# A change to a kernel

A Trainium2 kernel in raw Bass. Each change is traced through the code before it is run; then its result is given, and at the end why.

## The inputs

From the reference program:

~~~python
D_MODEL = 1024
BATCH = 1
SEQ = 512
DEPTH = 2
PLE_DIM = 256
HEAD_DIM = 64
DA_HEADS = 4
DA_V = 2 * HEAD_DIM
DA_QK = DA_HEADS * 2 * HEAD_DIM
DA_WIDTH = DA_HEADS * DA_V
MLA_HEADS = 8
MLA_NOPE = 64
MLA_ROPE = 32
MLA_V = 64
MLA_Q_RANK = 256
MLA_KV_RANK = 128
MLA_WIDTH = MLA_HEADS * MLA_V
SW_HEADS = 8
SW_KV_HEADS = 2
SW_GROUP = SW_HEADS // SW_KV_HEADS
SW_WINDOW = 128
SW_WIDTH = SW_HEADS * HEAD_DIM
N_BRANCHES = 3
REL_BUCKETS = 32
REL_MAX_DIST = 128
BIAS_HEADS = DA_HEADS + SW_HEADS
Q_BLOCK = 128
ROPE_THETA = 10000.0
EPS = 1e-6
NEG = -1e30
IN_SIZES = (DA_QK, DA_QK, DA_WIDTH, DA_WIDTH,
            MLA_Q_RANK, MLA_KV_RANK, MLA_ROPE, MLA_WIDTH,
            SW_HEADS * HEAD_DIM, SW_KV_HEADS * HEAD_DIM, SW_KV_HEADS * HEAD_DIM, SW_WIDTH,
            N_BRANCHES * D_MODEL)
IN_TOTAL = sum(IN_SIZES)
N_A_LAYERS = DEPTH // 2
N_B_LAYERS = DEPTH - N_A_LAYERS
RMS_EPS = 1e-6
RET_HEADS = D_MODEL // 256
RET_QK_DIM = D_MODEL // RET_HEADS
RET_CHUNK = 128
def setup_inputs(seed=0):
    out = dict(first_inputs(seed))
    for name, value in second_inputs(seed + 1).items():
        if name != "x":
            out[name + "_2"] = value
    return out
def setup_inputs(seed=0):
    import zlib
    import numpy as np
    out = dict(_drawn_inputs(seed))
    spreads = {}
    factors = {'mla_q_norm': 3.226,
     'sw_sinks': 3.552,
     'ret_gn_gain_2': 4.827,
     'kv_norm_2': 5.278,
     'norm_mix_post_2': 4.051,
     'norm_ffn_pre_2': 3.164,
     'norm_ffn_post_2': 4.727,
     'ffn_conv_b_2': 4.657}
    for name, (base, spread) in spreads.items():
        noise = np.random.default_rng([zlib.crc32(name.encode()), seed]).standard_normal(out[name].shape)
        drawn = base * np.exp(spread * noise) if base else spread * noise
        out[name] = __import__('jax').numpy.asarray(drawn.astype(out[name].dtype))
    for name, factor in factors.items():
        out[name] = (out[name] * factor).astype(out[name].dtype)
    return out
~~~

## The kernel

This version passes the check below. Parts that the changes do not touch are left out, as marked.

~~~python
import math
from contextlib import ExitStack, contextmanager
import numpy as np
import concourse.bass as bass
from concourse import mybir
F32 = mybir.dt.float32
F32R = mybir.dt.float32r
I32 = mybir.dt.int32
ALU = mybir.AluOpType
ACT = mybir.ActivationFunctionType
P = 128
SEQ = 512
QT = SEQ // P
D = 1024
KT = D // P
DEPTH = 2
HEAD = 64
ROPE = 32
# ... lines 19 to 29 left out
LBANKS = 4
S0, TURN, OUTB = 4, 6, 7
# ... lines 32 to 48 left out
for _l in range(DEPTH):
# ... lines 50 to 54 left out
SEMAPHORES = (
# ... lines 56 to 63 left out
    "v_turned", "v_token", "z_ready", "gate_in", "gate", "swapped", "rotated", "y_copied", "centred",
# ... lines 65 to 68 left out
CREDITS = {"chunk_done": RING, "lo_done": RING, "evicted": LBANKS, "scored": 2, "turned": 4,
           "pt_copied": 1, "pv_done": 2, "o_used": 1, "sum_used": 1}
# ... lines 71 to 85 stand in the diff
    def add(self, name, n):
        self.up(name, n)
        return n
    def one(self, name):
        return self.add(name, 1)
    def at(self, name, plus=0):
# ... lines 92 to 100 stand in the diff
        if n > 2:
            outer = dict(self.base)
            for s in per:
                self.k[s] = 0
            with self.eng.Fori(1, n - 1) as i:
                for s, v in per.items():
                    self.base[s] = outer.get(s, 0) + before.get(s, 0) + i * v if v else outer.get(s, 0) + before.get(s, 0)
# ... lines 108 to 117 left out
def constants():
# ... lines 119 to 139 left out
    ret = (1.0 / (10000.0 ** np.linspace(0.0, 1.0, P, dtype=np.float64))).astype(f)
# ... lines 141 to 158 left out
def two_stacks_kernel(nc, d, out):
    scratch = nc.dram_tensor("bias_vectors", (2, BHEADS, RV), F32, kind="Internal").ap()
    copies = nc.dram_tensor("bias_copies", (BHEADS, P, RV), F32, kind="Internal").ap()
    with ExitStack() as ctx:
        sems = {n: ctx.enter_context(nc.semaphore(n)) for n in SEMAPHORES}
# ... lines 164 to 166 left out
        X = sb("x_res", [P, KT, SEQ])
        HH = sb("h_hi", [P, KT, SEQ], F32R)
        HL = sb("h_lo", [P, KT, SEQ], F32R)
# ... lines 170 to 176 left out
        RSTD = sb("rstd", [P, SEQ])
# ... lines 178 to 186 left out
        def at(name, shape, offset, dt=F32):
            size = int(np.prod(shape[1:])) * 4
            assert offset + size <= arena_bytes, (name, offset + size, arena_bytes)
            return nc.alloc_sbuf_tensor_at(name, shape, dt, offset=base + offset)
        T1 = SEQ * 4
# ... lines 192 to 194 left out
        SQ1 = at("sq1", [P, KT, SEQ], KT * T1)
# ... lines 196 to 200 left out
        PL = at("ple_lo", [P, 2, SEQ], o + 4 * T1, F32R)
        QNH = at("qn_hi", [P, 2, SEQ], o, F32R)
        QNL = at("qn_lo", [P, 2, SEQ], o + 2 * T1, F32R)
        KNH = at("kvn_hi", [P, 1, SEQ], o + 4 * T1, F32R)
        KNL = at("kvn_lo", [P, 1, SEQ], o + 5 * T1, F32R)
# ... lines 206 to 246 left out
        SQ2 = at("sq2", [P, KT, SEQ], 0)
# ... lines 248 to 251 left out
        H2H = at("h2_hi", [P, KT, SEQ], 8 * T1, F32R)
        H2L = at("h2_lo", [P, KT, SEQ], 16 * T1, F32R)
# ... lines 254 to 258 left out
        DC = at("dil_cos", [P, SEQ], 49 * T1)
# ... lines 260 to 265 stand in the diff
        def sm(c, n=1):
            return SM[:, c:c + n]
        def gain(name, k=0):
            c = GAINS[name] + k
            return G[:, c:c + 1]
        banks = [ctx.enter_context(nc.psum_tensor(f"bank{b}", [P, SEQ], F32)) for b in range(8)]
# ... lines 272 to 309 left out
                pool.dma_start(dst, src).then_inc(sems["stage_loads"], t.add("stage_loads", 16))
# ... lines 311 to 339 left out
        def run(e):
            def stage(name, f, *args):
                assert STAGES[e.stage] == name
                e.stage += 1
                if e.stage > 1:
                    e.begin_stage()
                f(*args)
                e.end()
                for s in ("stage_pe", "stage_act", "stage_dve"):
                    if s != e.mine:
# ... lines 350 to 356 stand in the diff
                stage(f"sw{l}", e.attention, "sw", l)
                stage(f"gate{l}", e.gates, l)
# ... lines 359 to 375 stand in the diff
        def key_blocks(kind, i):
            n = min(i + 1, 2) if kind == "sw" else i + 1
            return i + 1 - n, n
        DAUX, DSCORES = 2, (3, 4, 5)
        def dil_bank(par, x):
            return (par + x) % 2
# ... lines 382 to 384 left out
        MLA_TILES = ((1, 0, 1, 2), (2, 0, 2, 3), (2, 1, 2, 3), (3, 0, 2, 4), (3, 1, 2, 4), (0, 0, 2, 4), (0, 1, 2, 4),
                     (1, 0, 1, 4))
        @block.tensor
        def _(pe):
            t = Tally(pe)
            class Programs:
                mine, stage = "stage_pe", 0
# ... lines 392 to 397 left out
                def setup(self):
# ... lines 399 to 403 left out
                    pe.wait_ge(sems["operand"], t.at("operand"))
# ... lines 405 to 421 left out
                    t.c += 1
# ... lines 423 to 432 stand in the diff
                    if k == 0:
                        self.bank_free(of)
                        self.begin()
                    ins = self.products(bank, k, 8, HH, HL, k, k == 0, k == KT - 1)
                    if k == KT - 1:
                        self.finish(ins)
                def sums(self, bank, n, src, name="squared"):
                    for k in range(n):
                        t.up(name)
# ... lines 442 to 448 stand in the diff
                def turn_v(self, src, bank=TURN):
                    for b in range(QT):
# ... lines 451 to 458 stand in the diff
                    t.up("operand")
                    self.sums(OUTB, 2, lambda k: SS[k][:])
                    self.sums(S0, 1, lambda k: SS[2][:])
                def attention(self, kind, l):
# ... lines 463 to 497 left out
                    def mla_tile(n):
                        bank, k, of_k, of = MLA_TILES[n]
                        hi, lo = (KNH, KNL) if of_k == 1 else (QNH, QNL)
# ... lines 501 to 548 left out
                                    pe.wait_ge(sems["v_token"], t.at("v_token"))
# ... lines 550 to 568 left out
                                        pe.wait_ge(sems["v_token"], t.at("v_token"))
# ... lines 570 to 594 left out
                def linear(self, parts, hi, lo, m, src=None):
                    if src is not None:
                        t.up("operand", KT)
                    def body(it):
                        for j in range(2):
                            self.bank_free(2)
                            for c in range(parts):
                                self.begin()
                                n = WIDTH[t.c]
                                for k in range(n):
                                    if src is not None and isinstance(it, int) and it + j == 0:
                                        pe.wait_ge(sems["operand"], t.at("operand", k + 1 - KT))
                                    ins = self.products(j, k, n, hi, lo, c * n + k, c + k == 0, c == parts - 1 and k == n - 1)
                                self.finish(ins)
# ... lines 609 to 635 stand in the diff
                            if j:
                                pe.wait_ge(sems["v_token"], t.at("v_token"))
# ... lines 638 to 641 left out
                        for kt in range(QT):
                            if kt >= 2:
                                t.up("operand")
                                pe.wait_ge(sems["operand"], t.at("operand"))
# ... lines 646 to 651 left out
                        pe.wait_ge(sems["operand"], t.at("operand"))
                        pe.wait_ge(sems["v_token"], t.at("v_token"))
# ... lines 654 to 661 left out
                        for j in range(4):
                            self.whole(j)
# ... lines 664 to 666 left out
                        ins.then_inc(sems["small"], t.one("small"))
# ... lines 668 to 679 stand in the diff
                    def post(x, begun):
                        if x % 3 < 2:
                            t.up("operand")
                            pe.wait_ge(sems["operand"], t.at("operand"))
                            if x % 3 == 0:
                                pe.wait_ge(sems["v_token"], t.at("v_token"))
                            else:
                                pe.wait_ge(sems["rotated"], t.at("rotated"))
                            pe.matmul(banks[DAUX][:], PERM[:], (TA, TB)[x % 3][:], start=True, stop=True).then_inc(sems["swapped"], t.one("swapped"))
                            t.up("rotated")
                        else:
                            pe.wait_ge(sems["evicted"], t.at("evicted", LBANKS - begun))
# ... lines 692 to 725 left out
                    def pair(par, more):
                        nxt = 1 - par
                        for u in range(len(UNITS)):
# ... lines 729 to 739 left out
                            for g, ks in enumerate((range(3, 5), range(5, 7), range(7, 8))):
                                t_group(u, g)
                                if more:
                                    tiles_of(nxt, u + 1, ks)
                            pv_unit(par, u)
# ... lines 745 to 752 stand in the diff
                    s_unit(0, 0)
                    def body(it):
                        pair(0, True)
                        pair(1, not isinstance(it, int) or it < KT // 2 - 1)
# ... lines 757 to 761 left out
        def _(act):
            t = Tally(act)
            def hi_part():
# ... lines 765 to 771 left out
                act.copy(WH[slot][:, 0:n], RAW[slot][:, 0:n]).then_inc(sems["hi_done"], t.one("hi_done"))
                t.c += 1
            def std():
                t.up("var_ready")
                act.wait_ge(sems["var_ready"], t.at("var_ready"))
                act.activation(VAR[:], VAR[:], ACT.Sqrt).then_inc(sems["std_ready"], t.one("std_ready"))
            def squares(n, src, dst):
                for k in range(n):
                    act.activation(dst(k), src(k), ACT.Square).then_inc(sems["squared"], t.one("squared"))
            class Programs:
                mine, stage = "stage_act", 0
# ... lines 783 to 788 left out
                def setup(self):
# ... lines 790 to 799 left out
                    t.up("operand", 2)
                    act.wait_ge(sems["operand"], t.at("operand"))
                    act.dma_start(scratch[0], RVF[:]).then_inc(sems["scratch"], t.add("scratch", 16))
                    act.dma_start(scratch[1], RVW[:]).then_inc(sems["scratch"], t.add("scratch", 16))
# ... lines 804 to 811 stand in the diff
                def v_out(self, dst, bank=TURN):
                    t.up("v_turned")
# ... lines 814 to 821 stand in the diff
                    squares(3, lambda k: LQ[:, k, :], lambda k: SS[k][:])
                    std()
                    std()
                def attention(self, kind, l):
# ... lines 826 to 832 left out
                    def c_unit(n_unit, i):
# ... lines 834 to 838 left out
                        act.copy(PT[n_unit % 2][:, 0:n * P], banks[TURN][:, 0:n * P]).then_inc(sems["pt_copied"], t.one("pt_copied"))
                    def start():
# ... lines 841 to 844 left out
                        act.activation(TC[:], (NZ if kind == "mla" else TC)[:], ACT.Silu).then_inc(sems["gate"], t.one("gate"))
# ... lines 846 to 881 left out
                def gates(self, l):
                    def body(it):
                        for j in range(6):
# ... lines 885 to 888 left out
                            act.activation(T_[:], T_[:], ACT.Sigmoid).then_inc(sems["gate"], t.one("gate"))
                    t.turns(4, body)
                def linear(self, parts, hi, lo, m, src=None):
                    if src is not None:
                        for k in range(KT):
                            act.copy(hi[:, k, :], src[:, k, :]).then_inc(sems["operand_hi"], t.one("operand_hi"))
                    def body(it):
                        for j in range(2 * parts):
# ... lines 897 to 902 stand in the diff
                            t.up("chunk_done")
                            act.wait_ge(sems["chunk_done"], t.at("chunk_done", CREDITS["chunk_done"]))
                            act.activation((TA, TB)[j][:], banks[2 * j][:], ACT.Sigmoid).then_inc(sems["gate"], t.one("gate"))
                    t.k["chunk_done"] = t.c - 1
# ... lines 907 to 924 stand in the diff
                        for e in range(4):
                            t.up("small")
                            act.wait_ge(sems["small"], t.at("small"))
                            act.copy(RY[:, e, :], banks[TURN + e % 2][:]).then_inc(sems["y_copied"], t.one("y_copied"))
# ... lines 929 to 936 left out
                        for e in range(4):
# ... lines 938 to 940 left out
                            act.activation(T_[:], T_[:], ACT.Silu).then_inc(sems["gate"], t.one("gate"))
                    t.turns(RET_HEADS, body)
                def dilated(self):
# ... lines 944 to 948 left out
                    def c_unit(u):
                        i, m = UNITS[u]
                        for g in range(3):
# ... lines 952 to 956 left out
                            act.copy(DPT[g][:, 0:n * P], banks[TURN][:, 0:n * P]).then_inc(sems["pt_copied"], t.one("pt_copied"))
                        t.up("pv_done")
                    def pair(par, more):
                        nxt = 1 - par
                        for u in range(len(UNITS)):
# ... lines 962 to 965 left out
                            if u == 0:
                                self.v_out(DVT[par][:, 2], DAUX)
# ... lines 968 to 971 left out
# ... lines 972 to 979 stand in the diff
                    def body(it):
                        pair(0, True)
                        pair(1, not isinstance(it, int) or it < KT // 2 - 1)
# ... lines 983 to 987 left out
        def _(dve):
            t = Tally(dve)
            def lo_part():
# ... lines 991 to 995 left out
                dve.tensor_tensor(WL[slot][:, 0:n], RAW[slot][:, 0:n], WH[slot][:, 0:n].bitcast(F32), ALU.subtract).then_inc(sems["lo_done"], t.one("lo_done"))
# ... lines 997 to 1006 left out
                dve.tensor_copy(hi, src).then_inc(sems["dve_step"], t.one("dve_step"))
                dve.wait_ge(sems["dve_step"], t.at("dve_step"))
                dve.tensor_tensor(lo, src, hi.bitcast(F32), ALU.subtract).then_inc(sems["dve_step"], t.one("dve_step"))
                dve.wait_ge(sems["dve_step"], t.at("dve_step"))
            def rstd(bank, n, dst=RSTD):
                t.up("summed")
                dve.wait_ge(sems["summed"], t.at("summed"))
                dve.tensor_scalar(VAR[:], banks[bank][:], 1.0 / n, EPS, ALU.mult, ALU.add).then_inc(sems["var_ready"], t.one("var_ready"))
                t.up("std_ready")
                dve.wait_ge(sems["std_ready"], t.at("std_ready"))
                dve.reciprocal(dst[:], VAR[:]).then_inc(sems["dve_step"], t.one("dve_step"))
                dve.wait_ge(sems["dve_step"], t.at("dve_step"))
            class Programs:
                mine, stage = "stage_dve", 0
# ... lines 1021 to 1026 left out
                def setup(self):
                    for n, c in (("lo_done", RING), ("evicted", LBANKS), ("scored", 2), ("o_used", 1), ("sum_used", 1)):
                        dve.sem_inc(sems[n], c)
                    dve.memset(ONES[:], 1.0).then_inc(sems["dve_step"], t.one("dve_step"))
                    dve.wait_ge(sems["dve_step"], t.at("dve_step"))
# ... lines 1032 to 1034 left out
                    dve.memset(TAB[BUCKETS:BUCKETS + 1, :], 1.0).then_inc(sems["operand"], t.one("operand"))
                    dve.wait_ge(sems["operand"], t.at("operand"))
                    dve.tensor_copy(ANG[:], POSI[:]).then_inc(sems["dve_step"], t.one("dve_step"))
                    dve.wait_ge(sems["dve_step"], t.at("dve_step"))
                    dve.tensor_scalar(ANG[:], ANG[:], COLS[:, 0:1], None, ALU.mult).then_inc(sems["dve_step"], t.one("dve_step"))
                    dve.wait_ge(sems["dve_step"], t.at("dve_step"))
                    dve.tensor_scalar(TC[:], ANG[:], 1.0 / (2 * math.pi), None, ALU.mult).then_inc(sems["dve_step"], t.one("dve_step"))
                    dve.wait_ge(sems["dve_step"], t.at("dve_step"))
                    dve.tensor_scalar(TC[:], TC[:], MAGIC, None, ALU.add).then_inc(sems["dve_step"], t.one("dve_step"))
                    dve.wait_ge(sems["dve_step"], t.at("dve_step"))
                    dve.tensor_scalar(TC[:], TC[:], -MAGIC, None, ALU.add).then_inc(sems["dve_step"], t.one("dve_step"))
                    dve.wait_ge(sems["dve_step"], t.at("dve_step"))
                    for part in (TWO_PI_A, TWO_PI_B, TWO_PI_C):
                        dve.scalar_tensor_tensor(ANG[:], TC[:], -part, ANG[:], ALU.mult, ALU.add).then_inc(sems["dve_step"], t.one("dve_step"))
                        dve.wait_ge(sems["dve_step"], t.at("dve_step"))
                    dve.tensor_scalar(TB[:], ANG[:], math.pi / 2, None, ALU.add).then_inc(sems["dve_step"], t.one("dve_step"))
                    dve.wait_ge(sems["dve_step"], t.at("dve_step"))
                    dve.tensor_scalar(TC[:], TB[:], math.pi, -2 * math.pi, ALU.is_gt, ALU.mult).then_inc(sems["dve_step"], t.one("dve_step"))
                    dve.wait_ge(sems["dve_step"], t.at("dve_step"))
                    dve.tensor_tensor(TB[:], TB[:], TC[:], ALU.add).then_inc(sems["dve_step"], t.one("dve_step"))
                    dve.wait_ge(sems["dve_step"], t.at("dve_step"))
                    dve.tensor_scalar(TB[:], TB[:], 3.1415925, -3.1415925, ALU.min, ALU.max).then_inc(sems["dve_step"], t.one("dve_step"))
                    dve.wait_ge(sems["dve_step"], t.at("dve_step"))
# ... lines 1058 to 1060 left out
                    dve.tensor_scalar(SIN[:], SIN[:], COLS[:, 1:2], None, ALU.mult).then_inc(sems["dve_step"], t.one("dve_step"))
                    dve.wait_ge(sems["dve_step"], t.at("dve_step"))
# ... lines 1063 to 1069 left out
                                ins.then_inc(sems["dve_step"], t.one("dve_step"))
                                dve.wait_ge(sems["dve_step"], t.at("dve_step"))
                    t.up("std_ready")
                    dve.wait_ge(sems["std_ready"], t.at("std_ready"))
                    for l in range(DEPTH):
                        dve.tensor_tensor(sm(LAMC + l), sm(DEN + 2 * l + 1), sm(DEN + 2 * l), ALU.subtract).then_inc(sems["dve_step"], t.one("dve_step"))
                        dve.wait_ge(sems["dve_step"], t.at("dve_step"))
                        dve.tensor_scalar(sm(LAMC + l), sm(LAMC + l), -LAM_INIT[l], None, ALU.add).then_inc(sems["dve_step"], t.one("dve_step"))
                        dve.wait_ge(sems["dve_step"], t.at("dve_step"))
                        dve.tensor_scalar(sm(SUBG + l), gain(f"subln{l}"), 1.0 - LAM_INIT[l], None, ALU.mult).then_inc(sems["dve_step"], t.one("dve_step"))
                        dve.wait_ge(sems["dve_step"], t.at("dve_step"))
                    t.up("small")
                    dve.wait_ge(sems["small"], t.at("small"))
                    for n, dst in enumerate((RVF, RVW)):
                        dve.tensor_copy(dst[:, 0:RV // 2], banks[2 * n][0:BHEADS, 0:RV // 2]).then_inc(sems["dve_step"], t.one("dve_step"))
# ... lines 1085 to 1099 stand in the diff
                        dve.scalar_tensor_tensor(m[:, k, :], m[:, k, :], gain(g, k), RSTD[:], ALU.mult, ALU.mult).then_inc(sems["dve_step"], t.one("dve_step"))
                    dve.wait_ge(sems["dve_step"], t.at("dve_step"))
# ... lines 1102 to 1109 stand in the diff
                    dve.tensor_tensor(TA[:], TA[:], COS[:], ALU.mult).then_inc(sems["dve_step"], t.one("dve_step"))
                    dve.wait_ge(sems["dve_step"], t.at("dve_step"))
                    dve.tensor_tensor(TB[:], TB[:], SIN[:], ALU.mult).then_inc(sems["dve_step"], t.one("dve_step"))
                    dve.wait_ge(sems["dve_step"], t.at("dve_step"))
                    dve.tensor_tensor(KR[:], TA[:], TB[:], ALU.add).then_inc(sems["operand"], t.one("operand"))
                    dve.wait_ge(sems["operand"], t.at("operand"))
                    rstd(OUTB, 2 * P, RSTD2)
                    for k in range(2):
                        dve.scalar_tensor_tensor(TA[:], LQ[:, k, :], gain(f"mlaq{l}", k), RSTD2[:], ALU.mult, ALU.mult).then_inc(sems["dve_step"], t.one("dve_step"))
                        dve.wait_ge(sems["dve_step"], t.at("dve_step"))
                        split(QNH[:, k, :], QNL[:, k, :], TA[:])
                    rstd(S0, P, RSTD2)
                    dve.scalar_tensor_tensor(TA[:], LQ[:, 2, :], gain(f"mlakv{l}"), RSTD2[:], ALU.mult, ALU.mult).then_inc(sems["dve_step"], t.one("dve_step"))
                    dve.wait_ge(sems["dve_step"], t.at("dve_step"))
                    split(KNH[:, 0, :], KNL[:, 0, :], TA[:])
                    t.up("stage_loads", 128)
                    dve.wait_ge(sems["stage_loads"], t.at("stage_loads"))
# ... lines 1127 to 1129 left out
                def attention(self, kind, l):
                    scale = float((HEAD + ROPE) ** -0.5) if kind == "mla" else float(HEAD ** -0.5)
# ... lines 1132 to 1150 left out
                        dve.tensor_tensor_reduce(SS[u % 4][:, 0:w], banks[S0 + m][:, 0:w], bias, 1.0, LOWEST, ALU.add, ALU.max, sm(MX + u)).then_inc(sems["dve_step"], t.one("dve_step"))
                        dve.wait_ge(sems["dve_step"], t.at("dve_step"))
# ... lines 1153 to 1309 left out
                def gates(self, l):
                    def body(it):
                        for j in range(6):
# ... lines 1313 to 1317 left out
                            dve.wait_ge(sems["gate"], t.at("gate"))
# ... lines 1319 to 1330 left out
                def linear(self, parts, hi, lo, m, src=None):
                    if src is not None:
                        for k in range(KT):
                            t.up("operand_hi")
                            dve.wait_ge(sems["operand_hi"], t.at("operand_hi"))
                            dve.tensor_tensor(lo[:, k, :], src[:, k, :], hi[:, k, :].bitcast(F32), ALU.subtract).then_inc(sems["operand"], t.one("operand"))
# ... lines 1337 to 1342 left out
                            dve.tensor_copy(m[:, n, :].rearrange("p o n -> p (o n)"), banks[j][:]).then_inc(sems["evicted"], t.one("evicted"))
# ... lines 1344 to 1351 stand in the diff
                    dve.wait_ge(sems["stage_loads"], t.at("stage_loads"))
                    for k in range(2):
                        dve.tensor_copy(PH[:, k, :], PX[:, k, :]).then_inc(sems["dve_step"], t.one("dve_step"))
                        dve.wait_ge(sems["dve_step"], t.at("dve_step"))
                        dve.tensor_tensor(PL[:, k, :], PX[:, k, :], PH[:, k, :].bitcast(F32), ALU.subtract).then_inc(sems["operand"], t.one("operand"))
                        dve.wait_ge(sems["operand"], t.at("operand"))
                    def body(it):
                        for j in range(2):
# ... lines 1360 to 1362 left out
                            dve.wait_ge(sems["gate"], t.at("gate"))
# ... lines 1364 to 1366 left out
                            xn = X[:, bass.ds(2 * it + j, 1), :].rearrange("p o n -> p (o n)")
                            dve.tensor_tensor(xn, xn, T_[:], ALU.add).then_inc(sems["dve_step"], t.one("dve_step"))
# ... lines 1369 to 1374 stand in the diff
                    def body(it):
                        for j in range(2):
                            def conv(c):
# ... lines 1378 to 1383 stand in the diff
                            dve.tensor_scalar(CO[j][:], GE[j][:, 0:SEQ], conv(0), conv(3), ALU.mult, ALU.add).then_inc(sems["dve_step"], t.one("dve_step"))
# ... lines 1385 to 1392 left out
                            t.up("gate")
                            dve.wait_ge(sems["gate"], t.at("gate"))
                            dve.tensor_tensor(TA[:], TA[:], GL[j][:], ALU.mult).then_inc(sems["dve_step"], t.one("dve_step"))
                            dve.wait_ge(sems["dve_step"], t.at("dve_step"))
                            n = bass.ds(2 * it + j, 1)
# ... lines 1398 to 1409 stand in the diff
                            dve.tensor_tensor(dst[:, 0, :], TA[:], RC[:], ALU.mult).then_inc(sems["dve_step"], t.one("dve_step"))
# ... lines 1411 to 1413 left out
                            dve.tensor_tensor(dst[:, 0, :], dst[:, 0, :], TC[:], ALU.subtract).then_inc(sems["rotated"], t.one("rotated"))
# ... lines 1415 to 1428 left out
                        for kt in range(QT):
# ... lines 1430 to 1433 left out
                            dve.tensor_tensor(RP[:, kt, kt * P:SEQ], banks[S0 + kt % 2][:, 0:n], dec, ALU.mult).then_inc(sems["operand"], t.one("operand"))
# ... lines 1435 to 1440 left out
                        for e in range(4):
                            dve.tensor_tensor(RY[:, e, :], RY[:, e, :], VAR[:], ALU.subtract).then_inc(sems["centred"], t.one("centred"))
                            dve.wait_ge(sems["centred"], t.at("centred"))
                        rstd(S0 + 1, RET_V, RSTD2)
                        for e in range(4):
# ... lines 1446 to 1453 left out
                            t.up("gate")
                            dve.wait_ge(sems["gate"], t.at("gate"))
# ... lines 1456 to 1458 left out
# ... lines 1459 to 1464 stand in the diff
                        chunk()
                        g, bank = x // 3, banks[dil_bank(par, x)]
                        if x % 3 == 0:
                            dve.scalar_tensor_tensor(TA[:], bank[:], float(HEAD ** -0.5), RSTD[:], ALU.mult, ALU.mult).then_inc(sems["evicted"], t.one("evicted"))
                        else:
                            dve.tensor_tensor((TB if x % 3 == 1 else DF)[:], bank[:], RSTD[:], ALU.mult).then_inc(sems["evicted"], t.one("evicted"))
                        dve.wait_ge(sems["evicted"], t.at("evicted", CREDITS["evicted"]))
                        if x % 3 < 2:
                            signal("operand")
                            dst, T_ = ((DQ, TA), (DK, TB))[x % 3]
                            dve.tensor_tensor(dst[par][:, g, :], T_[:], DC[:], ALU.mult).then_inc(sems["dve_step"], t.one("dve_step"))
# ... lines 1476 to 1510 left out
                    def pair(par, more, it):
# ... lines 1512 to 1529 left out
                        z = bass.ds(2 * it + par, 1)
                        dve.tensor_scalar(DO[:, z, :].rearrange("p o n -> p (o n)"), banks[OUTB][:], 1.0, None, ALU.mult).then_inc(sems["o_used"], t.one("o_used"))
                        if more:
                            u1(0)
# ... lines 1534 to 1539 stand in the diff
                    u1(0)
                    u2(0)
                    def body(it):
                        pair(0, True, it)
                        pair(1, not isinstance(it, int) or it < KT // 2 - 1, it)
# ... lines 1545 to 1565 left out
def lay_out(a):
# ... lines 1567 to 1602 left out
    kv, q = a["att_w_kv_2"], a["att_w_q_2"][0]
# ... lines 1604 to 1648 left out
~~~

## The check

Each version is built for the chip and then run in the instruction-level simulator with its race detector on. The run must end, and the outputs must be finite and agree with the reference within bounds. A version can fail by a data race, a semaphore race, a deadlock, NaN or inf, wrong values, a read of memory that it has not written, or a refusal by the build. The simulator fills memory that was never written with NaN and refuses most reads of bytes that still belong to an earlier tile.

## Change 1, to the kernel above

~~~diff
--- before.py
+++ after.py
@@ -71,15 +71,16 @@
 ALIASES = {"slot_free": "chunk_done", "raw_free": "lo_done"}
 STAGES = ["setup"]
 for _l in range(DEPTH):
-    STAGES += [f"{_s}{_l}" for _s in ("pre", "lat", "da", "mla", "sw", "gate", "wout", "post", "ple")]
-STAGES += ["pre_ret", "ret", "retout", "post_ret", "preffn0", "up0", "down0", "postffn0",
-           "pre_dil", "dil", "wo", "post_dil", "preffn1", "up1", "down1", "postffn1"]
+    STAGES += [f"{_s}{_l}" for _s in ("lat", "da", "mla", "sw", "gate", "wout", "post", "ple")]
+STAGES += ["ret", "retout", "post_ret", "up0", "down0", "postffn0",
+           "dil", "wo", "post_dil", "up1", "down1", "postffn1"]
 N_STAGES = len(STAGES)
 STAGE = {n: i for i, n in enumerate(STAGES)}
 class Tally:
     def __init__(self, eng):
         self.eng = eng
         self.base, self.k = {}, {}
+        self.extra = {}
         self.c = 0
     def up(self, name, n=1):
         self.k[name] = self.k.get(name, 0) + n
@@ -92,9 +93,18 @@
         value = self.base.get(name, 0) + self.k.get(name, 0) + plus
         assert not isinstance(value, int) or value > 0, (name, value)
         return value
+    def once(self, i, f):
+        if isinstance(i, int) and i == 0:
+            before = dict(self.k)
+            f()
+            for s, v in self.k.items():
+                self.extra[s] = self.extra.get(s, 0) + v - before.get(s, 0)
     def turns(self, n, body):
         before, c0 = dict(self.k), self.c
+        self.extra = {}
         body(0)
+        for s, v in self.extra.items():
+            before[s] = before.get(s, 0) + v
         per = {s: v - before.get(s, 0) for s, v in self.k.items()}
         per_c = self.c - c0
         assert n == 1 or per_c % RING == 0
@@ -260,6 +270,7 @@
         DS = at("dil_sin", [P, SEQ], 50 * T1)
         DM = [at("dil_mask0", [P, 2 * P], 51 * T1), at("dil_mask1", [P, SEQ], 52 * T1),
               at("dil_mask2", [P, SEQ], 53 * T1)]
+        SQD = at("dil_sq", [P, KT, SEQ], 33 * T1)
         PERM = at("perm_sb", [P, P], 51 * T1 + T1 // 2)
         DF = RSTD2
         MX, NM, DEN, ES, RC1, SINK, ST, NST, LAMC, SUBG = 0, 8, 16, 24, 32, 40, 48, 50, 56, 58
@@ -350,7 +361,6 @@
                         e.t.up(s)
             stage("setup", e.setup)
             for l in range(DEPTH):
-                stage(f"pre{l}", e.prenorm, [(HH, HL, f"pre{l}")], SQ1)
                 stage(f"lat{l}", e.latents, l)
                 stage(f"da{l}", e.attention, "da", l)
                 stage(f"mla{l}", e.attention, "mla", l)
@@ -359,17 +369,14 @@
                 stage(f"wout{l}", e.linear, 1, YH, YL, M1)
                 stage(f"post{l}", e.postnorm, M1, SQ1, f"post{l}")
                 stage(f"ple{l}", e.ple, l)
-            stage("pre_ret", e.prenorm, [(HH, HL, "mixpre0")], SQ1)
             stage("ret", e.retention)
             stage("retout", e.linear, 2, RH, RL, M2)
             stage("post_ret", e.postnorm, M2, SQ2, "mixpost0")
             for l in range(DEPTH):
                 if l == 1:
-                    stage("pre_dil", e.prenorm, [(HH, HL, "kv"), (H2H, H2L, "mixpre1")], SQ2)
                     stage("dil", e.dilated)
                     stage("wo", e.linear, 1, H2H, H2L, M2, DO)
                     stage("post_dil", e.postnorm, M2, SQ2, "mixpost1")
-                stage(f"preffn{l}", e.prenorm, [(HH, HL, f"ffnpre{l}")], SQ2)
                 stage(f"up{l}", e.ffn_up, l)
                 stage(f"down{l}", e.linear, 2, FHI, FLO, M2)
                 stage(f"postffn{l}", e.postnorm, M2, SQ2, f"ffnpost{l}")
@@ -423,10 +430,12 @@
                 def bank_free(self, of=LBANKS):
                     t.up("evicted")
                     pe.wait_ge(sems["evicted"], t.at("evicted", LBANKS - of))
-                def whole(self, bank, hi=HH, lo=HL, of=LBANKS):
+                def whole(self, bank, hi=HH, lo=HL, of=LBANKS, fresh=False):
                     self.bank_free(of)
                     self.begin()
                     for k in range(KT):
+                        if fresh:
+                            pe.wait_ge(sems["operand"], t.at("operand", k + 1 - KT))
                         ins = self.products(bank, k, 8, hi, lo, k, k == 0, k == KT - 1)
                     self.finish(ins)
                 def some(self, bank, k, of):
@@ -442,7 +451,7 @@
                         pe.wait_ge(sems[name], t.at(name))
                         ins = pe.matmul(banks[bank][:], ONES[:], src(k), start=(k == 0), stop=(k == n - 1))
                     ins.then_inc(sems["summed"], t.one("summed"))
-                def prenorm(self, targets, sq):
+                def prenorm(self, sq):
                     self.sums(OUTB, KT, lambda k: sq[:, k, :])
                 def postnorm(self, m, sq, g):
                     self.sums(OUTB, KT, lambda k: sq[:, k, :])
@@ -451,8 +460,11 @@
                         ins = pe.transpose(banks[bank][:, b * P:(b + 1) * P], src[:, b * P:(b + 1) * P], ID[:])
                     ins.then_inc(sems["v_turned"], t.one("v_turned"))
                 def latents(self, l):
+                    t.up("operand", KT)
                     for j in range(7):
-                        self.whole(j % LBANKS)
+                        self.whole(j % LBANKS, fresh=(j == 0))
+                        if j == 0:
+                            self.prenorm(SQ1)
                     pe.wait_ge(sems["evicted"], t.at("evicted", LBANKS))
                     self.turn_v(VF)
                     t.up("v_token")
@@ -609,27 +621,37 @@
                     t.turns(4, body)
                 def ple(self, l):
                     t.up("operand", 10)
-                    pe.wait_ge(sems["operand"], t.at("operand"))
                     def body(it):
                         for j in range(2):
                             self.bank_free(2)
                             self.begin()
+                            first = isinstance(it, int) and it + j == 0
                             for k in range(KT):
+                                if first:
+                                    pe.wait_ge(sems["operand"], t.at("operand", k + 1 - 10))
                                 self.products(2 * j, k, 10, HH, HL, k, k == 0, k == KT - 1)
+                            if first:
+                                pe.wait_ge(sems["operand"], t.at("operand"))
                             for k in range(2):
                                 ins = self.products(2 * j + 1, KT + k, 10, PH, PL, k, k == 0, k == 1)
                             self.finish(ins)
                     t.turns(4, body)
                 def ffn_up(self, l):
+                    t.up("operand", KT)
                     def body(it):
                         for j in range(2):
-                            self.whole(2 * j)
+                            self.whole(2 * j, fresh=(j == 0 and isinstance(it, int) and it == 0))
+                            if j == 0:
+                                t.once(it, lambda: self.prenorm(SQ2))
                             self.whole(2 * j + 1)
                     t.turns(FT // 2, body)
                 def retention(self):
+                    t.up("operand", KT)
                     def body(h):
                         for j in range(4):
-                            self.whole(j)
+                            self.whole(j, fresh=(j == 0 and isinstance(h, int) and h == 0))
+                            if j == 0:
+                                t.once(h, lambda: self.prenorm(SQ2))
                         for j in range(4):
                             self.whole(j)
                             pe.wait_ge(sems["evicted"], t.at("evicted", LBANKS))
@@ -668,12 +690,14 @@
                         self.sums(S0 + 1, 4, lambda e: RSQ[:, e, :])
                     t.turns(RET_HEADS, body)
                 def dilated(self):
-                    def tiles_of(par, x, ks):
+                    def tiles_of(par, x, ks, fresh=0):
                         hi, lo = (H2H, H2L) if x % 3 == 0 else (HH, HL)
                         if ks[0] == 0:
                             self.bank_free(2)
                             self.begin()
                         for k in ks:
+                            if fresh:
+                                pe.wait_ge(sems["operand"], t.at("operand", k + 1 + fresh))
                             ins = self.products(dil_bank(par, x), k, 8, hi, lo, k, k == 0, k == KT - 1)
                         if ks[-1] == KT - 1:
                             self.finish(ins)
@@ -745,8 +769,11 @@
                         if more:
                             pe.wait_ge(sems["rotated"], t.at("rotated"))
                             s_unit(nxt, 0)
+                    t.up("operand", 2 * KT)
                     for x in range(9):
-                        tiles_of(0, x, range(KT))
+                        tiles_of(0, x, range(KT), {0: -2 * KT, 1: -KT - 1}.get(x, 0))
+                        if x == 0:
+                            self.prenorm(SQD)
                         if x < 8:
                             post(x, False)
                     pe.wait_ge(sems["rotated"], t.at("rotated"))
@@ -804,8 +831,11 @@
                     act.wait_ge(sems["scratch"], t.at("scratch"))
                     t.up("small")
                 def prenorm(self, targets, sq):
-                    squares(KT, lambda k: X[:, k, :], lambda k: sq[:, k, :])
-                    std()
+                    for n, (hi, lo, g) in enumerate(targets):
+                        for k in range(KT):
+                            act.activation(hi[:, k, :], X[:, k, :], ACT.Copy, scale=gain(g, k)).then_inc(sems["operand_hi"], t.one("operand_hi"))
+                        if n == 0:
+                            squares(KT, lambda k: X[:, k, :], lambda k: sq[:, k, :])
                 def postnorm(self, m, sq, g):
                     squares(KT, lambda k: m[:, k, :], lambda k: sq[:, k, :])
                     std()
@@ -814,8 +844,11 @@
                     act.wait_ge(sems["v_turned"], t.at("v_turned"))
                     act.copy(dst, banks[bank][:].rearrange("p (b k) -> p b k", b=QT)).then_inc(sems["v_token"], t.one("v_token"))
                 def latents(self, l):
+                    self.prenorm([(HH, HL, f"pre{l}")], SQ1)
                     for j in range(7):
                         hi_part()
+                        if j == 0:
+                            std()
                     self.v_out(CV[:])
                     t.up("operand")
                     act.wait_ge(sems["operand"], t.at("operand"))
@@ -897,6 +930,8 @@
                             hi_part()
                     t.turns(4, body)
                 def ple(self, l):
+                    for k in range(KT):
+                        act.copy(HH[:, k, :], X[:, k, :]).then_inc(sems["operand_hi"], t.one("operand_hi"))
                     def body(it):
                         for j in range(2):
                             hi_part()
@@ -907,18 +942,24 @@
                     t.up("operand", 10)
                     t.turns(4, body)
                 def ffn_up(self, l):
+                    self.prenorm([(HH, HL, f"ffnpre{l}")], SQ2)
                     def body(it):
                         for j in range(2):
                             hi_part()
+                            if j == 0:
+                                t.once(it, std)
                             hi_part()
                             t.up("gate_in")
                             act.wait_ge(sems["gate_in"], t.at("gate_in"))
                             act.activation(GL[j][:], CO[j][:], ACT.Gelu_apprx_tanh).then_inc(sems["gate"], t.one("gate"))
                     t.turns(FT // 2, body)
                 def retention(self):
+                    self.prenorm([(HH, HL, "mixpre0")], SQ2)
                     def body(h):
                         for j in range(4):
                             hi_part()
+                            if j == 0:
+                                t.once(h, std)
                         for j in range(4):
                             hi_part()
                             self.v_out(RVT[:, :, j * P:(j + 1) * P])
@@ -972,8 +1013,11 @@
                             c_unit(u)
                         if more:
                             e_unit(0)
+                    self.prenorm([(H2H, H2L, "mixpre1"), (HH, HL, "kv")], SQD)
                     for x in range(9):
                         hi_part()
+                        if x == 0:
+                            std()
                         if x % 3 == 2 and x < 8:
                             self.v_out(DVT[0][:, x // 3], DAUX)
                     e_unit(0)
@@ -1085,15 +1129,13 @@
                         dve.wait_ge(sems["dve_step"], t.at("dve_step"))
                         dve.tensor_copy(dst[:, RV // 2:RV], banks[2 * n + 1][0:BHEADS, 0:RV // 2]).then_inc(sems["operand"], t.one("operand"))
                         dve.wait_ge(sems["operand"], t.at("operand"))
-                def prenorm(self, targets, sq):
+                def prenorm(self, targets):
                     for hi, lo, g in targets:
                         for k in range(KT):
-                            dve.tensor_scalar(hi[:, k, :], X[:, k, :], gain(g, k), None, ALU.mult).then_inc(sems["dve_step"], t.one("dve_step"))
-                        dve.wait_ge(sems["dve_step"], t.at("dve_step"))
-                        for k in range(KT):
+                            t.up("operand_hi")
+                            dve.wait_ge(sems["operand_hi"], t.at("operand_hi"))
                             dve.scalar_tensor_tensor(lo[:, k, :], X[:, k, :], gain(g, k), hi[:, k, :].bitcast(F32),
-                                    ALU.mult, ALU.subtract).then_inc(sems["dve_step"], t.one("dve_step"))
-                    rstd(OUTB, D)
+                                    ALU.mult, ALU.subtract).then_inc(sems["operand"], t.one("operand"))
                 def postnorm(self, m, sq, g):
                     rstd(OUTB, D)
                     for k in range(KT):
@@ -1102,8 +1144,11 @@
                     for k in range(KT):
                         dve.tensor_tensor(X[:, k, :], X[:, k, :], m[:, k, :], ALU.add).then_inc(sems["dve_step"], t.one("dve_step"))
                 def latents(self, l):
+                    self.prenorm([(HH, HL, f"pre{l}")])
                     for j, dst in enumerate((LQ[:, 0, :], LQ[:, 1, :], LQ[:, 2, :], TA[:], TB[:], CK[:], VF[:])):
                         lo_part()
+                        if j == 0:
+                            rstd(OUTB, D)
                         chunk()
                         dve.tensor_tensor(dst, banks[j % LBANKS][:], RSTD[:], ALU.mult).then_inc(sems["evicted"], t.one("evicted"))
                         dve.wait_ge(sems["evicted"], t.at("evicted", CREDITS["evicted"]))
@@ -1344,8 +1389,8 @@
                     t.turns(4, body)
                 def ple(self, l):
                     for k in range(KT):
-                        dve.tensor_copy(HH[:, k, :], X[:, k, :]).then_inc(sems["dve_step"], t.one("dve_step"))
-                        dve.wait_ge(sems["dve_step"], t.at("dve_step"))
+                        t.up("operand_hi")
+                        dve.wait_ge(sems["operand_hi"], t.at("operand_hi"))
                         dve.tensor_tensor(HL[:, k, :], X[:, k, :], HH[:, k, :].bitcast(F32), ALU.subtract).then_inc(sems["operand"], t.one("operand"))
                         dve.wait_ge(sems["operand"], t.at("operand"))
                     t.up("stage_loads", 16)
@@ -1369,6 +1414,7 @@
                             dve.wait_ge(sems["dve_step"], t.at("dve_step"))
                     t.turns(4, body)
                 def ffn_up(self, l):
+                    self.prenorm([(HH, HL, f"ffnpre{l}")])
                     for n in range(2):
                         dve.memset(GE[n][:, 0:2], 0.0).then_inc(sems["dve_step"], t.one("dve_step"))
                         dve.wait_ge(sems["dve_step"], t.at("dve_step"))
@@ -1378,6 +1424,8 @@
                                 k = GAINS[f"conv{l}"] + c * FT + 2 * it + j
                                 return G[:, bass.ds(k, 1)]
                             lo_part()
+                            if j == 0:
+                                t.once(it, lambda: rstd(OUTB, D))
                             chunk()
                             dve.tensor_tensor(GE[j][:, 2:SEQ + 2], banks[2 * j][:], RSTD[:], ALU.mult).then_inc(sems["evicted"], t.one("evicted"))
                             dve.wait_ge(sems["evicted"], t.at("evicted", CREDITS["evicted"]))
@@ -1398,12 +1446,15 @@
                             split(FHI[:, n, :].rearrange("p o n -> p (o n)"), FLO[:, n, :].rearrange("p o n -> p (o n)"), TA[:])
                     t.turns(FT // 2, body)
                 def retention(self):
+                    self.prenorm([(HH, HL, "mixpre0")])
                     t.up("stage_loads", 48)
                     dve.wait_ge(sems["stage_loads"], t.at("stage_loads"))
                     def body(h):
                         for dst, b in ((RQ, 0), (RK, 2)):
                             for a in range(2):
                                 lo_part()
+                                if b + a == 0:
+                                    t.once(h, lambda: rstd(OUTB, D))
                                 chunk()
                                 dve.tensor_tensor((TA, TB)[a][:], banks[b + a][:], RSTD[:], ALU.mult).then_inc(sems["evicted"], t.one("evicted"))
                                 dve.wait_ge(sems["evicted"], t.at("evicted", CREDITS["evicted"]))
@@ -1459,6 +1510,7 @@
                             split(RH[:, n, :].rearrange("p o n -> p (o n)"), RL[:, n, :].rearrange("p o n -> p (o n)"), TC[:])
                     t.turns(RET_HEADS, body)
                 def dilated(self):
+                    self.prenorm([(H2H, H2L, "mixpre1"), (HH, HL, "kv")])
                     t.up("stage_loads", 96)
                     dve.wait_ge(sems["stage_loads"], t.at("stage_loads"))
                     def evict(par, x):
@@ -1534,6 +1586,8 @@
                             u2(0)
                     for x in range(9):
                         lo_part()
+                        if x == 0:
+                            rstd(OUTB, D)
                         evict(0, x)
                         if x % 3 < 2:
                             rotate(0, x)
~~~

### Trace

1. Diff, in order.
 - `STAGES` and `run` lose `pre*`, `pre_ret`, `pre_dil`, `preffn*`.
 - `Tally` gains `extra` and `once`; `turns` folds `extra` into `before`.
 - `SQD` is new, at 33*T1, [P, KT, SEQ].
 - PE: `whole(fresh=)`, `prenorm(sq)`, per-k `operand` waits in latents, ple, ffn_up, retention and dilated; sums into `OUTB` after the first chunk.
 - ACT: `prenorm` writes `hi` by `ACT.Copy` with a gain scale, raising `operand_hi`, then the squares; `std()` moves behind the first `hi_part`; ple copies `HH`.
 - DVE: `prenorm` writes only `lo`, raising `operand`; `rstd(OUTB, D)` moves behind the first `lo_part`.
 - Retention squares move from `SQ1` to `SQ2`, dilated squares from `SQ2` to `SQD`; target order in dilated is reversed.

2. Does `once` keep loop counts right? For PE `squared` in ffn_up, let the count before `turns` be B. Trip 0 adds 8 only through `once`, so k = B+8 and `extra` = 8. Then `before` = B+8 and `per` = 0, and the Fori base is outer + B + 8 through `if v else`.
 - For DVE `dve_step`, trip 0 adds 1 in `rstd` plus v regular ones. `before` becomes B+1, `per` = v, and at i = 1 the base is B+1+v, the true value; a middle trip adds v again.
 - On a register trip and on trip n-1, `isinstance(i, int) and i == 0` is false, so nothing is emitted. `t.c` is untouched by `prenorm` and `std`. The printed arithmetic is exact.

3. PE waits on `operand`. In latents, retention and ffn_up, `t.up("operand", KT)` precedes, and `t.at("operand", k + 1 - KT)` gives B+1 at k=0, B+4 at k=3 and B+8 at k=7. DVE raises these in k order, each by the instruction that wrote `lo[:, k, :]`. That instruction also followed a wait on `operand_hi` for the same k, so `hi` is covered transitively.
 - In ple the total is 10: k=0 gives B+1, k=7 gives B+8, and `t.at("operand")` = B+10 precedes the PH and PL products.

4. Dilated. DVE writes H2 first (B+1..B+8), then HH (B+9..B+16). For x=0, `fresh` = -16 from B+16 gives B+1..B+8, and `x % 3 == 0` selects H2. `post(0)` then does `t.up("operand")`, making B+17. For x=1, `fresh` = -9 gives B+17+k+1-9 = B+9+k, the k-th HH increment. The odd-looking -KT-1 is right.

5. Can the new cross-waiting deadlock? DVE does 8 `lo`, `lo_part`, then `rstd` waits `summed`. PE's sums come after `whole(0)`, which needs `operand`, `hi_done` and `lo_done` of chunk 0 only. ACT runs `hi` copies, squares, `hi_part` 0, then `std()`, which waits `var_ready`. Every prerequisite precedes the blocking wait on its own queue: `summed`, then `var_ready`, then `std_ready`, then the reciprocal, then `chunk()`. Bank credits (4) allow PE to continue past the unevicted chunk 0. In dilated the limit is 2, but `rstd` needs only x=0 and the sums, which PE issues before `post(0)`. No cycle.

6. PSUM: the sums go to `OUTB` = bank 7, while latents, ffn and retention products use 0-3 and the dilated ones 0/1. Retention later copies y from `banks[TURN + e % 2]`, so bank 7 is reused; PE waits on `evicted` first, and DVE evicts only after its `rstd` has read bank 7. Dilated uses 2-5 for auxiliary work and scores, with bank 7 for PV much later. No two engines meet there.

7. ACT's `operand` tally: latents still says `t.up("operand")` once, yet DVE now raises `operand` 8 times before KR. With setup value B, ACT waits B+1 while KR's increment is B+9. The wait passes after the first `lo`. Does anything depend on it? ACT next squares `LQ[:, k, :]` into `SS[k]`. Before that, `v_out` waits `v_turned`; PE raised that after `pe.wait_ge(sems["evicted"], t.at("evicted", LBANKS))`, meaning all seven evictions, LQ included, are complete.
 - The early wait guards no LQ read. Overwriting `SS` would matter if it shared bytes with TA, TB or KR; that placement is left out, and TA stays in use by DVE after KR anyway. Only DVE raises `operand` here, in queue order, each with a wait chain, so the >= test stays well defined.
 - Parts of ACT's `attention`, with any later wait on `operand` there, are left out. The lag is a real weakness, but no printed access is exposed by it.

8. Square buffers. `SQ1` in latents: LQ, TA and the others are evicted after `rstd`, hence after PE's sums. `SQ2` in ffn_up: FHI/FLO writes follow `rstd` too, though `dve.memset(GE[n][:, 0:2], 0.0)` precedes it; GE's offset is left out. `SQD` spans 33..41 T1, clear of H2H/H2L (8..24) and of the dilated tables at 49 and above. Its possible aliases at 33..41 are written by DVE after `rstd` or by ACT after `std`, both behind `summed`. Pool loads into these regions are gated in lines left out.

9. Engine legality: `act.activation(hi, X, ACT.Copy, scale=gain(g, k))` uses a [P, 1] scale. The Trainium skill's ScalarE page permits scale as a per-partition pointer and computes func(scale*in+bias) in fp32. Output goes to SBUF in F32R, as the weight copy does. `lo` subtracts the stored `hi`, so the hi+lo pair still gives X*gain. All operands of DVE's `scalar_tensor_tensor` are full 128-partition tiles starting together.

10. Removed stages took barriers with them. X reads by ACT and DVE are still behind the barrier of the stage before. HH reuse follows the same barrier, since every HH reader was in an earlier stage. RSTD is written and read by DVE only, with a `dve_step` wait inside `rstd`. VAR passes by `var_ready` and `std_ready`.

11. Weighing: counts, banks and wait chains close. The riskiest access is ACT's read of LQ behind a wait that is now too low; `pe.wait_ge(sems["evicted"], t.at("evicted", LBANKS))` ahead of `turn_v` closes it. Residual risk is a race through hidden aliases or ACT's lagging `operand` tally. The forecast is a pass.

Verdict before the run: it passes the check (chance of passing: 69 in 100).

### Result

The version passed the check.

## Why change 1 passed

A near version failed with a data race:

~~~text
RaceCondition: Single-core race (core 0)
READ(perm_sb_130) without proper synchronization with prior op WRITE(perm_sb_130) that updates stage_loads to 432, but this READ only waited on stage_loads >= 336. The prior op is SDMA packets on SWDGE queue 0 (qPoolDynamic) engines 0,1,2,3,4,5,6,7,8,9,10,11,12,13,14,15 (#50 on engine 0).
Prior Instruction I-961 :  PL DMACopy out=[dt.float32@perm_sb_130_set:[[128, 128], [1, 128]]] in=[dt.float32@in_perm_set:[[128, 128], [1, 128]]] queue=qPoolDynamic mode=Copy oob_is_err=True cce_op=AluOpType.bypass single_packet=False ant_dge_precooked=False  update:S[stage_loads]+=16
[cut]
~~~

From that version to this one:

~~~diff
--- before.py
+++ after.py
@@ -691,5 +691,5 @@
                     t.turns(RET_HEADS, body)
                 def dilated(self):
-                    def tiles_of(par, x, ks, fresh=False):
+                    def tiles_of(par, x, ks, fresh=0):
                         hi, lo = (H2H, H2L) if x % 3 == 0 else (HH, HL)
                         if ks[0] == 0:
@@ -698,5 +698,5 @@
                         for k in ks:
                             if fresh:
-                                pe.wait_ge(sems["operand"], t.at("operand", k + 1 - KT))
+                                pe.wait_ge(sems["operand"], t.at("operand", k + 1 + fresh))
                             ins = self.products(dil_bank(par, x), k, 8, hi, lo, k, k == 0, k == KT - 1)
                         if ks[-1] == KT - 1:
@@ -770,8 +770,7 @@
                             pe.wait_ge(sems["rotated"], t.at("rotated"))
                             s_unit(nxt, 0)
+                    t.up("operand", 2 * KT)
                     for x in range(9):
-                        if x < 2:
-                            t.up("operand", KT)
-                        tiles_of(0, x, range(KT), x < 2)
+                        tiles_of(0, x, range(KT), {0: -2 * KT, 1: -KT - 1}.get(x, 0))
                         if x == 0:
                             self.prenorm(SQD)
~~~

The easiest place to break is PE's `operand` count in `dilated`. DVE's `prenorm` raises it 16 times (H2 B+1 to B+8, HH B+9 to B+16), then waits on `stage_loads`, and raises B+17 (likely by `signal("operand")`, body not printed) only after evicting x=0.

`post(0)` must wait for B+17, because its matmul reads `PERM` and `TA`. `t.up("operand", 2 * KT)` before the loop makes it so: B+16, then `post`'s own `t.up("operand")` gives B+17. The negative `fresh` offsets, -16 and -9, still give B+1 to B+8 and B+9 to B+16 for the products.

The near version added KT per tile. At `post(0)` its count was B+8+1 = B+9, which is only the first HH low part, raised before DVE's `stage_loads` wait. The message agrees: the `perm_sb` read had `stage_loads` >= 336, but the load brings it to 432, and 432-336 = 96, the amount in DVE's `t.up("stage_loads", 96)`. The rule, from code and message: a wait covers only what precedes the increment at that value. An early read of `TA` by the same matmul is likely too, not shown by the message.

The trace in hindsight. The forecast was right. Step 4 decided it: B+17 at `post(0)` and B+9+k for x=1 both recount correctly. It did not add that B+17 also carries DVE's `stage_loads` wait to the `PERM` read, the point on which the near version failed; step 11 named ACT's LQ read as riskiest instead.

Step 7's doubt about ACT's `operand` count and step 8's about aliases rested on left-out lines. So did step 8's "behind `summed`" for unprinted buffers and step 10's barriers. The result settles these for the simulator only; the chip was not run.

To carry over. When one counting semaphore gains new increments ahead of old ones, recount the value at every later wait on it, and check which other waits, such as a load's, the producer had passed before that increment.
